# A change to a kernel

A Trainium2 kernel in Tile. Each change is traced through the code before it is run; then its result is given, and at the end why.

## The inputs

From the reference program:

~~~python
D_MODEL = 2048
BATCH = 1
SEQ = 256
DEPTH = 1
CHUNK = 64
NORM_EPS = 1e-6
N_ADA = 6
A_HEADS = 8
A_HEAD_DIM = 128
A_WIDTH = A_HEADS * A_HEAD_DIM
IDX_HEADS = 16
IDX_DIM = 64
TOPK_MAX = 256
Q_BLOCK = 64
B_HEADS = 8
B_HEAD_DIM = 128
B_WIDTH = B_HEADS * B_HEAD_DIM
PEER_HEADS = 8
PEER_N_KEYS = 128
PEER_N_EXPERTS = PEER_N_KEYS * PEER_N_KEYS
PEER_KEY_DIM = 256
PEER_HALF = PEER_KEY_DIM // 2
PEER_TOPK = 16
PEER_TOKEN_BLOCK = 128
IN_WIDTHS = (A_WIDTH, A_WIDTH, A_WIDTH, IDX_HEADS * IDX_DIM, IDX_DIM, IDX_HEADS,
             B_WIDTH, B_WIDTH, B_WIDTH, B_WIDTH, D_MODEL, D_MODEL)
IN_WIDTH = 3 * A_WIDTH + IDX_HEADS * IDX_DIM + IDX_DIM + IDX_HEADS + 4 * B_WIDTH + 2 * D_MODEL
kernel_name = "hybrid_dsa_hgrn2_peer_adaln_block"
_drawn_inputs = setup_inputs
def setup_inputs(seed: int = 0) -> dict:
    key = jax.random.key(seed)
    ks = jax.random.split(key, 20)
    f32 = jnp.float32
    nrm = lambda k, shape, s: jax.random.normal(k, shape, f32) * s
    return {
        "x": nrm(ks[0], (BATCH, SEQ, D_MODEL), 1.0),
        "c": nrm(ks[1], (BATCH, D_MODEL), 1.0),
        "w_ada": nrm(ks[2], (DEPTH, D_MODEL, N_ADA * D_MODEL), 0.5 * D_MODEL ** -0.5),
        "b_ada": nrm(ks[3], (DEPTH, N_ADA * D_MODEL), 0.01),
        "norm_mix": 1.0 + nrm(ks[4], (DEPTH, D_MODEL), 0.01),
        "norm_ffn": 1.0 + nrm(ks[5], (DEPTH, D_MODEL), 0.01),
        "w_in": nrm(ks[6], (DEPTH, D_MODEL, IN_WIDTH), D_MODEL ** -0.5),
        "lb_logits": nrm(ks[7], (DEPTH + 1, B_WIDTH), 0.5),
        "hgrn_gain": 1.0 + nrm(ks[8], (DEPTH, B_HEAD_DIM), 0.01),
        "w_up_a": nrm(ks[9], (DEPTH, A_WIDTH, D_MODEL), A_WIDTH ** -0.5),
        "w_up_b": nrm(ks[10], (DEPTH, B_WIDTH, D_MODEL), B_WIDTH ** -0.5),
        "w_out": nrm(ks[11], (DEPTH, D_MODEL, D_MODEL), D_MODEL ** -0.5),
        "peer_w_q": nrm(ks[12], (DEPTH, D_MODEL, PEER_HEADS * PEER_KEY_DIM), D_MODEL ** -0.5),
        "peer_keys": nrm(ks[13], (DEPTH, PEER_HEADS, 2, PEER_N_KEYS, PEER_HALF), PEER_HALF ** -0.5),
        "peer_u": nrm(ks[14], (DEPTH, PEER_N_EXPERTS, D_MODEL), D_MODEL ** -0.5),
        "peer_v": nrm(ks[15], (DEPTH, PEER_N_EXPERTS, D_MODEL), PEER_HEADS ** -0.5),
        "final_norm": 1.0 + nrm(ks[16], (D_MODEL,), 0.01),
    }
def setup_inputs(seed=0):
    import zlib
    import numpy as np
    out = dict(_drawn_inputs(seed))
    spreads = {}
    factors = {'b_ada': 5.448,
     'norm_mix': 8.0,
     'norm_ffn': 64.0,
     'lb_logits': 7.901,
     'hgrn_gain': 39.548,
     'final_norm': 33.161}
    for name, (base, spread) in spreads.items():
        noise = np.random.default_rng([zlib.crc32(name.encode()), seed]).standard_normal(out[name].shape)
        drawn = base * np.exp(spread * noise) if base else spread * noise
        out[name] = __import__('jax').numpy.asarray(drawn.astype(out[name].dtype))
    for name, factor in factors.items():
        out[name] = (out[name] * factor).astype(out[name].dtype)
    return out
~~~

## The kernel

This version passes the check below. Parts that the changes do not touch are left out, as marked.

~~~python
from collections import deque
from contextlib import ExitStack
import concourse.bass as bass
import concourse.tile as tile
from concourse import mybir
from concourse.masks import make_identity
F32 = mybir.dt.float32
F32R = mybir.dt.float32r
# ... lines 9 to 14 stand in the diff
PSUM = bass.MemoryType.PSUM
DRAM = bass.MemoryType.DRAM
P = 128
T = 256
D = 2048
KT = D // P
NH = 8
EPS = 1e-6
IDX_SCALE = (64 * 16) ** -0.5
ATT_SCALE = 128 ** -0.5
NOT_ADMISSIBLE = -3.0e38
TAKEN = -3.4e38
BETWEEN = -3.2e38
# ... lines 28 to 33 stand in the diff
        self.raw_pools = raw_pools
        self.ahead = ahead
        self.todo = deque()
        self.loaded = deque()
        self.ready = deque()
        self.n = 0
        self.nraw = 0
        self.pin = None
        self.pool_every = 0
    def add(self, aps):
        self.todo.extend(aps)
    def raw(self, ap):
# ... lines 46 to 49 left out
        if self.pin:
            self.pin(i)
        return t
    def load(self):
        self.loaded.append(self.raw(self.todo.popleft()))
    def _split(self):
        if not self.loaded:
            self.load()
        raw = self.loaded.popleft()
# ... lines 59 to 63 left out
        eng = self.nc.gpsimd if on_pool else self.nc.vector
        i = eng.tensor_sub(lo, raw, hi.bitcast(F32))
        if self.pin and self.n <= 4:
            self.pin(i)
        self.ready.append((hi, lo))
    def next(self):
        while (self.todo or self.loaded) and len(self.ready) <= self.ahead:
            self._split()
        return self.ready.popleft()
def build(tc, a):
    nc = tc.nc
    root = ExitStack()
    const = root.enter_context(tc.tile_pool(name="const", bufs=1))
    raws = root.enter_context(tc.tile_pool(name="raws", bufs=3))
    his = root.enter_context(tc.tile_pool(name="his", bufs=3))
    los = root.enter_context(tc.tile_pool(name="los", bufs=3))
    hpool = root.enter_context(tc.tile_pool(name="hpool", bufs=2))
    psum = root.enter_context(tc.tile_pool(name="psum", bufs=8, space=PSUM))
    dram = root.enter_context(tc.tile_pool(name="dram", bufs=1, space=DRAM))
    def bank(name="bank"):
        return psum.tile([P, 512], F32, tag="bank", name=name)
    def mm(out, lhsT, rhs, start, stop):
        return nc.tensor.matmul(out, lhsT, rhs, start=start, stop=stop, skip_group_check=True)
    feed = Feed(nc, [raws], his, los, ahead=2)
    ident = const.tile([P, P], F32, name="ident")
    make_identity(nc, ident)
    eps_col = const.tile([P, 1], F32, name="eps_col")
# ... lines 91 to 93 left out
    mod = const.tile([P, 6, KT], F32, name="mod")
# ... lines 95 to 101 left out
    more = p1.enter_context(tc.tile_pool(name="more", bufs=2))
    feed.raw_pools = [raws, more, raws, more, raws]
# ... lines 104 to 106 left out
    small = ctx1.enter_context(tc.tile_pool(name="small", bufs=1))
# ... lines 108 to 124 left out
    feed.pin = tc.keep_in_program_order
# ... lines 126 to 130 left out
    cond = small.tile([P, D], F32, name="cond")
    warm = const.tile([P, 1], F32, name="warm")
# ... lines 133 to 139 left out
    pin = tc.keep_in_program_order
# ... lines 141 to 145 left out
        for _ in range(n):
# ... lines 147 to 149 left out
    for c0, c1, on_act in ((0, 1024, 0), (1024, 2048, 0), (2048, 3072, 1), (3072, 3584, 0), (3584, 4096, 1)):
# ... lines 151 to 167 left out
    def split(hi, lo, v, lo_eng=None):
        nc.scalar.activation(hi, v, AF.Copy)
        (lo_eng or nc.vector).tensor_sub(lo, v, hi.bitcast(F32))
# ... lines 171 to 187 left out
    def products(out, whi, wlo, w0, rh, rl, start, stop, after=None):
        w = slice(w0, w0 + 128)
        if after is None:
            i = mm(out, whi[:, w], rh, start, False)
        else:
            with tc.issue_after(after.ins):
                i = mm(out, whi[:, w], rh, start, False)
        mm(out, whi[:, w], rl, False, False)
        mm(out, wlo[:, w], rh, False, stop)
        return i
    def ada_rest(sections):
        for sec in sections:
            for m in range(KT):
                for u in range(2):
                    ada_dot(dots[:, 16 * (sec - 2) + m, u:u + 1], feed.raw(a["w_ada2"][sec - 2, m, u]), 1024 * u)
                    yield 1200
            d = dots[:, 16 * (sec - 2):16 * (sec - 1), :]
            nc.vector.tensor_add(mod[:, sec, :], d[:, :, 0], d[:, :, 1])
            nc.vector.tensor_add(mod[:, sec, :], mod[:, sec, :], bada[:, sec, :])
            if sec == 4:
                nc.vector.tensor_mul(mod[:, sec, :], mod[:, sec, :], cols[:, 1, :])
            have.add(sec)
            yield 200
    class Behind:
        def __init__(self, width=1):
            self.width = width
            self.waiting = deque()
            self.jobs = deque()
            self.budget = 0.0
        def add(self, *jobs):
            self.waiting.extend(jobs)
        def _fill(self):
            while self.waiting and len(self.jobs) < self.width:
                self.jobs.append(self.waiting.popleft())
        def run(self, ns):
            self.budget = min(self.budget, 0.0) + ns
            self._fill()
            for job in list(self.jobs):
                while self.budget > 0:
                    try:
                        cost = next(job)
                    except StopIteration:
                        self.jobs.remove(job)
                        self._fill()
                        break
                    if cost is LATER:
                        break
                    self.budget -= cost
        def finish(self):
            while self.jobs or self.waiting:
                self.run(1e9)
# ... lines 239 to 261 stand in the diff
        out = ps[:, :T]
        total = nunits * 8
        for u in range(nunits):
            whi, wlo = feed.next()
            for kk in range(8):
                k = u * 8 + kk
                products(out, whi, wlo, kk * 128, rh[:, k, :], rl[:, k, :], k == 0, k == total - 1)
            tick(main, side)
        return out
    def stacked_block(main, side):
        ps = bank("ps_w")
        for u in range(2):
            whi, wlo = feed.next()
            for kk in range(8):
                k, w = u * 8 + kk, slice(kk * 128, kk * 128 + 128)
                mm(ps, whi[:, w], h2(k).rearrange("p z t -> p (z t)"), k == 0, False)
                mm(ps[:, T:], wlo[:, w], h2(k, 0), False, k == KT - 1)
            tick(main, side)
        return ps
    def s_block(rh, rl, main, side):
        ps = [bank(f"ps_s{tt}") for tt in range(2)]
        for u in range(8):
            whi, wlo = feed.next()
            for kk in range(2):
                k = 2 * u + kk
                w = slice(kk * 512, kk * 512 + 512)
                for tt in range(2):
                    ts = slice(tt * 128, tt * 128 + 128)
                    mm(ps[tt], rh[:, k, ts], whi[:, w], k == 0, False)
                    mm(ps[tt], rl[:, k, ts], whi[:, w], False, False)
                    mm(ps[tt], rh[:, k, ts], wlo[:, w], False, k == KT - 1)
            tick(main, side)
        return ps
    def units_of(src, blocks):
        feed.add([src[b, u] for b in blocks for u in range(src.shape[1])])
    dsa = big(name="dsa")
    qi = dsa[:, 0:2048].rearrange("p (h t) -> p h t", h=NH)
# ... lines 299 to 306 left out
    qa = qk[:, 0:2048].rearrange("p (h t) -> p h t", h=NH)
    ka = qk[:, 2048:4096].rearrange("p (h t) -> p h t", h=NH)
# ... lines 309 to 326 left out
    feed.pool_every = 3
    h1_tile(0)
    step = 0
    for c, ks in enumerate(CHUNKS):
        for s in range(3):
            banks = [bank(f"set{s}_{b}") for b in range(8)]
            for k in ks:
# ... lines 334 to 340 left out
                units = [feed.next(), feed.next()]
                if step in makes:
                    h1_tile(makes[step])
                for b in range(16):
                    whi, wlo = units[b // 8]
# ... lines 346 to 353 left out
            for i, (ps, dst) in enumerate(zip(banks, into[s])):
                parts = [(dst, ps)] if not isinstance(dst, tuple) else [
# ... lines 356 to 373 left out
    def index_scores():
        ps = bank("ps_wi")
        for tt in range(2):
# ... lines 377 to 380 left out
        for tt in range(2):
            s = 128 * (tt + 1)
            tq = slice(tt * 128, tt * 128 + 128)
            for h2 in range(8):
                ps = bank("ps_dots")
                pv = ps.rearrange("p (z t) -> p z t", z=2)
# ... lines 387 to 408 left out
        ps = bank("ps_lg").rearrange("p (z t) -> p z t", z=2)
# ... lines 410 to 419 left out
        nc.vector.tensor_reduce(mx, l, axis=AX.X, op=ALU.max, negate=True)
# ... lines 421 to 452 left out
    AHEAD = 4
# ... lines 454 to 461 left out
        ps = s_block(hh, hl, *W_A)
        for tt in range(2):
# ... lines 464 to 472 left out
    def recurrence():
        zt = big(name="zt")
        keep = zt[:, 0:1024]
# ... lines 476 to 484 left out
        nc.gpsimd.iota(ti, pattern=[[1, P]], base=0, channel_multiplier=0)
        nc.gpsimd.iota(si, pattern=[[0, P]], base=0, channel_multiplier=1)
# ... lines 487 to 509 left out
        for half in range(2):
            nc.scalar.activation(heads(qr, half), heads(qr, half), AF.Silu)
        for half in range(2):
# ... lines 513 to 518 left out
        for half in range(2):
# ... lines 520 to 524 left out
        for half in range(2):
# ... lines 526 to 544 left out
            last = v[:, :, 0, 63:64].to_broadcast([P, 8, 64])
# ... lines 546 to 563 left out
            hv = lambda t_: t_.rearrange("p (h z l) -> p h z l", h=4, z=2)
# ... lines 565 to 581 left out
            todo = deque()
# ... lines 583 to 611 left out
            for i in range(2):
                pso = bank("ps_r").rearrange("p (h t) -> p h t", h=2)
                for z in range(2):
                    h = 2 * i + z
                    e0 = (4 * half + h) * 128
                    av = at[:, h, :, :].rearrange("p z t -> p (z t)")
# ... lines 618 to 637 left out
        ps = s_block(hh, hl, *W_A)
        for tt in range(2):
# ... lines 640 to 644 left out
    feed.pool_every = 0
# ... lines 646 to 677 left out
    x2d = dram.tile([P, 2, D], F32, name="x2d")
# ... lines 679 to 681 left out
    while 4 not in have:
# ... lines 683 to 685 left out
    def turn(q):
        for tt in range(2):
# ... lines 688 to 690 left out
            turned.append((x2t[:, tt, 512 * q:512 * q + 512], ps))
    def turned_out():
        while turned:
            dst, ps = turned.pop()
            nc.scalar.activation(dst, ps, AF.Copy)
    for n in range(KT):
        o = w_block(2, mixh, mixl, *W_Y)
        if n == KT - 2:
            ada_bg.finish()
        nc.vector.scalar_tensor_tensor(x2[:, n, :], o, mod[:, 2, n:n + 1], xr[:, n, :],
                                       op0=ALU.mult, op1=ALU.add)
        nc.scalar.activation(sq2[:, n, :], x2[:, n, :], AF.Square)
        if 0 < n < KT - 2:
            nc.gpsimd.tensor_add(sq2[:, 0, :], sq2[:, 0, :], sq2[:, n, :])
        if n in ON_POOL:
            nc.scalar.activation(sq2[:, n, :], x2[:, n, :], AF.Copy, scale=mod[:, 4, n:n + 1])
# ... lines 707 to 709 left out
    ps_ms = bank("ps_ms2")
    for i, n in enumerate((0, KT - 2, KT - 1)):
        mm(ps_ms[:, :T], ones_mean, sq2[:, n, :], i == 0, i == 2)
    turn(2)
    turn(3)
    rs2 = small.tile([P, T], F32, tag="rs", name="rs2")
    nc.scalar.activation(rs2, ps_ms[:, :T], AF.Sqrt, bias=eps_col)
    nc.vector.reciprocal(rs2, rs2)
    h2s = [hpool.tile([P, 8, 2, T], F32R, tag="h", name="h2") for _ in range(2)]
    def h2(k, z=slice(0, 2)):
        return h2s[k // 8][:, k % 8, z, :]
    def lower(n):
        pin(nc.vector.scalar_tensor_tensor(h2(n, 1), sq2[:, n, :], mod[:, 3, n:n + 1],
                                           h2(n, 0).bitcast(F32), op0=ALU.add, op1=ALU.subtract))
    for n in range(KT):
        t1 = sq2[:, n, :]
        if n in ON_POOL:
            nc.gpsimd.tensor_mul(t1, t1, rs2)
        else:
            pin(nc.vector.scalar_tensor_tensor(t1, x2[:, n, :], mod[:, 4, n:n + 1], rs2, op0=ALU.mult, op1=ALU.mult))
        nc.scalar.activation(h2(n, 0), t1, AF.Identity, bias=mod[:, 3, n:n + 1])
        if n > 1:
            lower(n - 2)
    lower(KT - 2)
    lower(KT - 1)
    turned_out()
    nc.gpsimd.dma_start(x2d, x2t)
    ctx1.close()
# ... lines 738 to 748 stand in the diff
    keys = rp.tile([P, 16, 128], F32, name="keys")
# ... lines 750 to 757 stand in the diff
            for f in range(2):
                mm(ps[:, tt, f, :], qT[:, f, tt * 128:(tt + 1) * 128], keys[:, 2 * h + f, :], True, True)
        s = r2.tile([P, 2, 2, 128], F32, name="s_rt")
        nc.scalar.activation(s, ps, AF.Copy)
        yield 100
        topS = r2.tile([P, 2, 2, 16], F32, name="topS")
        topI = r2.tile([P, 2, 2, 16], U32, name="topI")
        best = r2.tile([P, 2, 16], F32, name="best")
        pos = r2.tile([P, 2, 16], U32, name="pos")
        for tt in range(2):
            for f in range(2):
                v, ix = topS[:, tt, f, :], topI[:, tt, f, :]
                s2 = r2.tile([P, 128], F32, name="s2_rt")
                nc.vector.max(v[:, 0:8], s[:, tt, f, :])
                nc.vector.max_index(ix[:, 0:8], v[:, 0:8], s[:, tt, f, :])
                nc.vector.match_replace(s2, v[:, 0:8], s[:, tt, f, :], TAKEN)
                nc.vector.max(v[:, 8:16], s2)
                nc.vector.max_index(ix[:, 8:16], v[:, 8:16], s2)
# ... lines 776 to 778 left out
            nc.vector.tensor_tensor(cd,
                                    topS[:, tt, 0, :].rearrange("p (a o) -> p a o", o=1).to_broadcast([P, 16, 16]),
                                    topS[:, tt, 1, :].rearrange("p (o b) -> p o b", o=1).to_broadcast([P, 16, 16]),
                                    op=ALU.add)
            v, ix = best[:, tt, :], pos[:, tt, :]
            c2 = r2.tile([P, 256], F32, name="c2")
            nc.vector.max(v[:, 0:8], cf)
            nc.vector.max_index(ix[:, 0:8], v[:, 0:8], cf)
            nc.vector.match_replace(c2, v[:, 0:8], cf, TAKEN)
            yield 1340
            nc.vector.max(v[:, 8:16], c2)
            nc.vector.max_index(ix[:, 8:16], v[:, 8:16], c2)
            yield 670
        g = gates.tile([P, 2, 16], F32, name="gate")
        gs = r2.tile([P, 2, 1], F32, name="gs")
        nc.vector.tensor_sub(g, best, best[:, :, 0:1].to_broadcast([P, 2, 16]))
        nc.scalar.activation(g, g, AF.Exp)
        ab = r2.tile([P, 2, 2, 16], U32, name="ab")
        abf = r2.tile([P, 2, 2, 16], F32, name="abf")
        topF = r2.tile([P, 2, 2, 16], F32, name="topF")
        nc.vector.tensor_scalar(ab[:, :, 0, :], pos, 4, None, op0=ALU.logical_shift_right)
        nc.vector.tensor_scalar(ab[:, :, 1, :], pos, 15, None, op0=ALU.bitwise_and)
# ... lines 801 to 803 left out
        nc.vector.tensor_reduce(gs, g, axis=AX.X, op=ALU.add)
        nc.vector.reciprocal(gs, gs)
        nc.vector.tensor_mul(g, g, gs.to_broadcast([P, 2, 16]))
        eq = r2.tile([P, 4, 16, 16], F32, name="eq")
        nc.vector.tensor_tensor(
            eq, abf.rearrange("p z f (s o) -> p (z f) s o", o=1).to_broadcast([P, 4, 16, 16]),
            iota.rearrange("p (y o b) -> p y o b", y=1, o=1).to_broadcast([P, 4, 16, 16]), op=ALU.is_equal)
        yield 1400
        nc.vector.tensor_mul(eq, eq, topF.rearrange("p z f (o b) -> p (z f) o b", o=1)
                             .to_broadcast([P, 4, 16, 16]))
        yield 1100
        ij = r2.tile([P, 2, 2, 16], F32, name="ij")
        nc.vector.tensor_reduce(ij.rearrange("p z f s -> p (z f) s"), eq, axis=AX.X, op=ALU.add)
        at = r2.tile([P, 2, 2, 16], F32, name="at")
        addr = gates.tile([P, 2, 16], U32, name="addr")
        i_, j_, d_, w_ = ij[:, :, 0, :], ij[:, :, 1, :], at[:, :, 0, :], at[:, :, 1, :]
        nc.vector.tensor_sub(d_, i_, j_)
        nc.vector.tensor_scalar(w_, d_, 0.0, 128.0, op0=ALU.is_lt, op1=ALU.mult)
        nc.vector.tensor_add(d_, d_, w_)
# ... lines 823 to 834 stand in the diff
            whi, wlo = feed.next()
            for kk in range(8):
                k = u * 8 + kk
                products(ps[:, :T], whi, wlo, kk * 128, h2(k, 0), h2(k, 1), k == 0, k == KT - 1)
            tick(main, side)
        return ps[:, :T]
    def w_pair():
        pss = [bank("ps_w"), bank("ps_w")]
        for u in range(2):
            two = [feed.next(), feed.next()]
            for kk in range(8):
                k = u * 8 + kk
                for ps, (whi, wlo) in zip(pss, two):
                    products(ps[:, :T], whi, wlo, kk * 128, h2(k, 0), h2(k, 1), k == 0, k == KT - 1)
        return [ps[:, :T] for ps in pss]
    bg.width = 1
    for h in range(NH):
        qT = r2.tile([P, 2, T], F32, name="qT", bufs=NH)
        pair = w_pair() if h == 0 else None
        for f in range(2):
            nc.scalar.activation(qT[:, f, :], pair[f] if pair else q_block(900, 0), AF.Copy)
# ... lines 856 to 977 stand in the diff
        else:
            pin(nc.vector.tensor_add(x, x, y))
        pin(nc.scalar.activation(junk[:, q, :], x, AF.Square, accum_out=ss[:, tt, q:q + 1]))
    def weigh(eng, tt, q):
        pin(eng.tensor_mul(part(ye, tt, q), part(xe, tt, q), frow[:, 512 * q:512 * q + 512]))
    def scale_out(eng, tt, q):
        y, r = part(ye, tt, q), ss[:, tt, 4:5]
        if eng is nc.scalar:
            pin(nc.scalar.activation(y, y, AF.Copy, scale=r))
        else:
            pin(eng.tensor_scalar(y, y, r, None, op0=ALU.mult))
        pin(nc.sync.dma_start(part(a["out"].rearrange("z p d -> p z d"), tt, q), y))
    def root_mean(tt):
        r = ss[:, tt, 4:5]
        pin(nc.vector.tensor_reduce(r, ss[:, tt, 0:4], axis=AX.X, op=ALU.add))
# ... lines 993 to 1023 stand in the diff
    import numpy as np
    f = {k: np.asarray(v) for k, v in inp.items()}
    asc = np.ascontiguousarray
    def col(v):
        return asc(v.reshape(-1, 128).T)
    def t_blocks(w, kt):
        n = w.shape[1] // 128
        u = kt // 8
        return asc(w.reshape(u, 8, 128, n, 128).transpose(3, 0, 2, 1, 4).reshape(n, u, 128, 1024))
    def s_blocks(w):
        n = w.shape[1] // 512
        return asc(w.reshape(8, 2, 128, n, 512).transpose(3, 0, 2, 1, 4).reshape(n, 8, 128, 1024))
    r = {}
    r["xT"] = asc(f["x"][0].T.reshape(16, 128, 256).transpose(1, 0, 2))
    r["c"] = asc(f["c"])
    r["cols"] = asc(np.stack([col(f["norm_mix"][0]), col(f["norm_ffn"][0])], 1))
    r["final"] = asc(f["final_norm"].reshape(1, 2048))
    r["bada"] = asc(f["b_ada"][0].reshape(6, 16, 128).transpose(2, 0, 1))
    r["lbl"] = asc(f["lb_logits"].reshape(2, 8, 128).transpose(2, 0, 1))
    r["gain"] = asc(f["hgrn_gain"][0].reshape(128, 1))
    wa = f["w_ada"][0].T.reshape(6, 16, 128, 2048)
    r["w_ada1"] = asc(wa[1::-1].transpose(1, 0, 2, 3))
    r["w_ada2"] = asc(wa[2:].reshape(4, 16, 128, 2, 1024).transpose(0, 1, 3, 2, 4))
    w = f["w_in"][0]
    cut = np.cumsum([0, 1024, 1024, 1024, 1024, 64, 16, 1024, 1024, 1024, 1024, 2048, 2048])
    qa, ka, va, qi, ki, wi, qb, fb, ib, gb, g_a, g_b = [w[:, cut[i]:cut[i + 1]] for i in range(12)]
    sets = np.concatenate([qi, qa[:, :896], ki, wi, wi, wi, wi, ka, fb[:, :768], qa[:, 896:], gb[:, 768:896],
                           fb[:, 768:], qb, gb[:, :768]], 1)
    r["w_sets"] = asc(sets.reshape(16, 128, 3, 2, 1024).transpose(2, 0, 3, 1, 4))
    r["w_t"] = t_blocks(np.concatenate([gb[:, 896:], g_a, g_b], 1), 16)
    r["w_s"] = s_blocks(np.concatenate([va, ib], 1))
    r["w_up"] = asc(np.stack([t_blocks(f["w_up_a"][0], 8)[:, 0], t_blocks(f["w_up_b"][0], 8)[:, 0]]))
    r["w_out"] = t_blocks(f["w_out"][0], 16)
    r["w_q"] = t_blocks(f["peer_w_q"][0], 16)
    r["keys"] = asc(f["peer_keys"][0].reshape(16, 128, 128).transpose(2, 0, 1))
    u = f["peer_u"][0].reshape(128, 128, 2, 8, 128)
# ... lines 1060 to 1067 stand in the diff
    import concourse.bacc as bacc
    from concourse.bass_utils import run_bass_kernel_spmd
    arrays = layout(inputs)
    nc = bacc.Bacc("TRN2", target_bir_lowering=False, num_devices=1)
    aps = {n: nc.dram_tensor(n, v.shape, mybir.dt.from_np(v.dtype), kind="ExternalInput").ap()
           for n, v in arrays.items()}
    aps["out"] = nc.dram_tensor("out", (2, 128, 2048), F32, kind="ExternalOutput").ap()
    with tile.TileContext(nc, schedule_with_timeline_sim=True) as tc:
        build(tc, aps)
    r = run_bass_kernel_spmd(nc, [arrays], core_ids=[0])
    return r.results[0]["out"].reshape(1, 256, 2048)
~~~

## The check

Each version is built for the chip and then run in the instruction-level simulator with its race detector on. The run must end, and the outputs must be finite and agree with the reference within bounds. A version can fail by a data race, a semaphore race, a deadlock, NaN or inf, wrong values, a read of memory that it has not written, or a refusal by the build. The simulator fills memory that was never written with NaN and refuses most reads of bytes that still belong to an earlier tile. Tile gives a tile its slot at its first write; tiles of one tag take their slots in the order in which the code first writes them, while other ready work may be reordered; a deadlock over slots is found when the kernel is built.

## Change 1, to the kernel above

~~~diff
--- before.py
+++ after.py
@@ -9,6 +9,7 @@
 BF16 = mybir.dt.bfloat16
 U8 = mybir.dt.uint8
 U32 = mybir.dt.uint32
+I32 = mybir.dt.int32
 AF = mybir.ActivationFunctionType
 ALU = mybir.AluOpType
 AX = mybir.AxisListType
@@ -28,6 +29,15 @@
 MASKED = -1.0e30
 LEVELS = (64, 32, 16, 8, 4, 2, 1)
 LATER = object()
+NS = 120
+SLOTS = 86
+OVER = 16
+END0 = 70
+BEGIN1 = 14
+RING = 72
+J_ROUTED = 36
+J_TILE = (64, 106)
+J_LISTS = 121
 class Feed:
     def __init__(self, nc, raw_pools, hi, lo, ahead):
         self.nc, self.hi_pool, self.lo_pool = nc, hi, lo
@@ -239,23 +249,29 @@
             self.budget = 0.0
     gtab = [dram.tile([P, 128 * 128], F32, name=f"gtab{tt}") for tt in range(2)]
     zeros_d = dram.tile([P, 1024], F32, name="zeros_d")
+    hid = dram.tile([P, 129 * T], F32, name="hid")
     def clear_table():
         z = raws.tile([P, 1024], F32, tag="raw", name="zeros")
         nc.gpsimd.memset(z, 0.0)
-        nc.sync.dma_start(zeros_d, z)
-        yield
-        yield
+        pin(nc.sync.dma_start(zeros_d, z))
+        pin(nc.sync.dma_start(hid[:, 128 * T:], z[:, 0:T]))
+        for _ in range(32):
+            yield
         for c in range(16):
             for tt in range(2):
-                nc.sync.dma_start(gtab[tt][:, 1024 * c:1024 * c + 1024], zeros_d)
+                pin(nc.sync.dma_start(gtab[tt][:, 1024 * c:1024 * c + 1024], zeros_d))
+                yield
                 yield
     clearing = clear_table()
+    gbg = Behind()
+    state = {"j": 0}
     ada_bg, bg = Behind(), Behind(3)
     ada_bg.add(ada_rest((2, 4, 3)))
     have = set()
     def tick(main, side):
         next(clearing, None)
         bg.run(main)
+        gbg.run(1400)
         ada_bg.run(side)
     def w_block(nunits, rh, rl, main, side, kbase=0):
         ps = bank("ps_w")
@@ -738,11 +754,20 @@
     p1.close()
     feed.raw_pools = [raws]
     pa = ExitStack()
-    alo = pa.enter_context(tc.tile_pool(name="alo", bufs=1, reuse_waits="tile")).tile([P, 64, T], F32, name="alo")
-    lows = pa.enter_context(tc.tile_pool(name="lows", bufs=2, reuse_waits="tile"))
-    gates = pa.enter_context(tc.tile_pool(name="gates", bufs=4, reuse_waits="tile"))
-    gld = pa.enter_context(tc.tile_pool(name="gld", bufs=2, reuse_waits="tile"))
-    first = pa.enter_context(tc.tile_pool(name="first", bufs=1, reuse_waits="tile"))
+    kp = pa.enter_context(tc.tile_pool(name="keep", bufs=1, reuse_waits="tile"))
+    late = kp.tile([P, 128 - NS, T], F32, name="late")
+    vidx = kp.tile([P, SLOTS + 1], U32, name="vidx")
+    hidx = kp.tile([P, SLOTS + 1], U32, name="hidx")
+    bad = kp.tile([P, 1], I32, name="bad")
+    pu = ExitStack()
+    lists = pu.enter_context(tc.tile_pool(name="lists", bufs=1, reuse_waits="tile"))
+    fl = lists.tile([P, 2, NS], F32, name="fl")
+    tcol = lists.tile([P, 1], F32, name="tcol")
+    nc.gpsimd.iota(tcol, pattern=[[0, 1]], base=0, channel_multiplier=1, allow_small_or_imprecise_dtypes=True)
+    hid0 = pu.enter_context(tc.tile_pool(name="hid0", bufs=1, reuse_waits="tile")).tile([P, RING, 128], F32, name="hid0")
+    hid1 = [pu.enter_context(tc.tile_pool(name="hid1", bufs=1, reuse_waits="tile")).tile([P, NS // 2, 128], F32, name="hid1a")]
+    lows = pu.enter_context(tc.tile_pool(name="lows", bufs=2, reuse_waits="tile"))
+    gates = pu.enter_context(tc.tile_pool(name="gates", bufs=NH, reuse_waits="tile"))
     route = ExitStack()
     rp = route.enter_context(tc.tile_pool(name="route", bufs=1, reuse_waits="tile"))
     r2 = route.enter_context(tc.tile_pool(name="route2", bufs=2, reuse_waits="tile"))
@@ -750,8 +775,15 @@
     nc.gpsimd.dma_start(keys, a["keys"])
     iota = rp.tile([P, 16], F32, name="iota")
     nc.gpsimd.iota(iota, pattern=[[1, 16]], base=0, channel_multiplier=0, allow_small_or_imprecise_dtypes=True)
-    tcol = rp.tile([P, 1], F32, name="tcol")
-    nc.gpsimd.iota(tcol, pattern=[[0, 1]], base=0, channel_multiplier=1, allow_small_or_imprecise_dtypes=True)
+    heads_done = []
+    def scatter(h, tt):
+        g, addr = heads_done[h]
+        for slot in range(16):
+            i = nc.gpsimd.indirect_dma_start(
+                out=gtab[tt].rearrange("p (x o) -> (p x) o", o=1),
+                out_offset=bass.IndirectOffsetOnAxis(ap=addr[:, tt, slot:slot + 1], axis=0),
+                in_=g[:, tt, slot:slot + 1], in_offset=None, compute_op=ALU.add)
+            pin(i)
     def route_head(h, qT):
         ps = bank("ps_sc").rearrange("p (z f n) -> p z f n", z=2, f=2)
         for tt in range(2):
@@ -823,12 +855,11 @@
         nc.vector.tensor_scalar(w_, j_, 128.0, tcol, op0=ALU.mult, op1=ALU.add)
         nc.vector.scalar_tensor_tensor(addr, d_, 16384.0, w_, op0=ALU.mult, op1=ALU.add)
         yield 1700
-        for slot in range(16):
-            for tt in range(2):
-                nc.gpsimd.indirect_dma_start(
-                    out=gtab[tt].rearrange("p (x o) -> (p x) o", o=1),
-                    out_offset=bass.IndirectOffsetOnAxis(ap=addr[:, tt, slot:slot + 1], axis=0),
-                    in_=g[:, tt, slot:slot + 1], in_offset=None, compute_op=ALU.add)
+        heads_done.append((g, addr))
+        scatter(h, 0)
+        if h == NH - 1:
+            for hh_ in range(NH):
+                scatter(hh_, 1)
     def q_block(main, side):
         ps = bank("ps_w")
         for u in range(2):
@@ -856,122 +887,283 @@
         if h == 0:
             units_of(a["w_u"], range(128))
         bg.add(route_head(h, qT))
-    ahi = None
-    def hidden(j):
-        return alo[:, j, :] if j < 64 else ahi[:, j - 64, :]
+    def rows_of(tt, j, n):
+        if tt == 0:
+            return hid0[:, j % RING:j % RING + n, :]
+        return hid1[j // (NS // 2)][:, j % (NS // 2):j % (NS // 2) + n, :]
     def u_evac(j, ps):
         low = lows.tile([P, T], F32, name="low")
         nc.scalar.activation(low, ps[:, T:], AF.Copy)
         nc.vector.tensor_add(low, low, ps[:, :T])
-        nc.scalar.activation(hidden(j), low, AF.Gelu)
-    pb = ExitStack()
-    J_ROUTED = 36
-    for j in range(128):
-        if j == J_ROUTED:
-            bg.finish()
-            route.close()
-            ahi = pb.enter_context(tc.tile_pool(name="ahi", bufs=1, reuse_waits="tile")).tile(
-                [P, 64, T], F32, name="ahi")
-        if j == 120:
-            feed.add([a["w_v"][jj, hf] for jj in range(126) for hf in range(2)])
-            feed.add([a["w_v"][126, 0], a["w_v"][126, 1], a["w_v"][127, 1]])
-        u_evac(j, stacked_block(1100, 0))
-    bg.finish()
-    gloaded = deque()
-    def load_gates(n):
-        if n < 64:
-            t = gld.tile([P, 2, 2, 128], F32, name="gates")
+        if j < NS:
             for tt in range(2):
-                nc.gpsimd.dma_start(t[:, tt], gtab[tt][:, 256 * n:256 * n + 256])
-            gloaded.append(t)
-    def apply_gates(n):
-        if n < 64:
-            half = alo if n < 32 else ahi
-            hv = half[:, 2 * n % 64:2 * n % 64 + 2, :].rearrange("p j (z t) -> p j z t", z=2)
-            nc.vector.tensor_mul(hv, hv, gloaded.popleft().rearrange("p z j t -> p j z t"))
-    load_gates(0)
-    load_gates(1)
-    apply_gates(0)
-    pc_ = ExitStack()
-    av = hpool.tile([P, KT, T], F32R, tag="h", name="av")
-    xw = hpool.tile([P, 4, 1024], F32, tag="h", name="xw")
-    cond = xw[:, 0:2, :].rearrange("p s k -> p (s k)")
-    nc.gpsimd.dma_start(cond, a["c"].to_broadcast([P, D]))
-    def last_gate():
+                nc.scalar.activation(rows_of(tt, j, 1)[:, 0, :], low[:, tt * 128:tt * 128 + 128], AF.Gelu)
+        else:
+            nc.scalar.activation(late[:, j - NS, :], low, AF.Gelu)
+        state["j"] = j + 1
+    hid_v = hid.rearrange("p (j t) -> p j t", t=T)
+    def gating(tt):
+        queue = nc.sync if tt == 0 else nc.gpsimd
+        loaded = deque()
+        def load(n):
+            if 4 * n < NS:
+                t = gld.tile([P, 4, 128], F32, name="gl")
+                pin(queue.dma_start(t, gtab[tt][:, 512 * n:512 * n + 512]))
+                loaded.append(t)
+        while state["j"] < J_TILE[tt]:
+            yield LATER
+        load(0)
+        load(1)
+        yield LATER
+        yield LATER
+        for n in range(NS // 4):
+            while state["j"] < 4 * n + 4:
+                yield LATER
+            r = rows_of(tt, 4 * n, 4)
+            pin(nc.vector.tensor_mul(r, r, loaded.popleft()))
+            load(n + 2)
+            pin(nc.vector.tensor_reduce(fl[:, tt, 4 * n:4 * n + 4], r, axis=AX.X, op=ALU.max,
+                                        apply_absolute_value=True))
+            pin(nc.sync.dma_start(hid_v[:, 4 * n:4 * n + 4, tt * 128:tt * 128 + 128], r))
+            yield 1300
+    def make_lists():
+        w1 = lambda n, name, dt=F32: lists.tile([P, n], dt, name=name)
+        iota_n = w1(128, "iota_n")
+        nc.gpsimd.iota(iota_n, pattern=[[1, 128]], base=0, channel_multiplier=0, allow_small_or_imprecise_dtypes=True)
+        rev = w1(NS, "rev")
+        nc.vector.tensor_scalar(rev, iota_n[:, 0:NS], -1.0, 128.0, op0=ALU.mult, op1=ALU.add)
+        while state["j"] < J_LISTS:
+            yield LATER
+        b = lists.tile([P, 2, NS], F32, name="b")
+        sel = lists.tile([P, 3, NS], F32, name="sel")
+        key = w1(NS, "key")
+        pin(nc.vector.tensor_scalar(b, fl, 0.0, None, op0=ALU.is_gt))
+        any_, b0, both = sel[:, 0, :], sel[:, 1, :], sel[:, 2, :]
+        nc.vector.tensor_copy(b0, b[:, 0, :])
+        nc.vector.tensor_mul(both, b[:, 0, :], b[:, 1, :])
+        nc.vector.tensor_tensor(any_, b[:, 0, :], b[:, 1, :], op=ALU.max)
+        nc.vector.scalar_tensor_tensor(key, b0, 256.0, rev, op0=ALU.mult, op1=ALU.add)
+        nc.vector.scalar_tensor_tensor(key, both, -128.0, key, op0=ALU.mult, op1=ALU.add)
+        nc.vector.tensor_mul(key, key, any_)
+        yield 1800
+        cnt = w1(4, "cnt")
+        nc.vector.tensor_reduce(cnt[:, 0:3], sel, axis=AX.X, op=ALU.add)
+        ob = w1(2, "ob")
+        t1 = w1(4, "t1")
+        nc.vector.tensor_scalar(ob[:, 0:1], cnt[:, 0:1], float(SLOTS), 0.0, op0=ALU.subtract, op1=ALU.max)
+        nc.vector.tensor_scalar(t1[:, 0:1], cnt[:, 0:1], float(SLOTS + OVER), None, op0=ALU.is_gt)
+        nc.vector.tensor_scalar(t1[:, 1:2], cnt[:, 1:2], float(END0), None, op0=ALU.is_gt)
+        nc.vector.tensor_sub(cnt[:, 3:4], cnt[:, 1:2], cnt[:, 2:3])
+        nc.vector.tensor_scalar(t1[:, 2:3], cnt[:, 3:4], float(BEGIN1), None, op0=ALU.is_lt)
+        nc.vector.tensor_reduce(ob[:, 1:2], t1[:, 0:3], axis=AX.X, op=ALU.add)
+        tri = w1(128, "tri")
+        ones_ = w1(128, "ones_l")
+        nc.vector.tensor_scalar(tri, iota_n, tcol, None, op0=ALU.is_gt)
+        nc.vector.memset(ones_, 1.0)
+        ps = bank("ps_list")
+        mm(ps[:, 0:2], tri, ob, True, True)
+        mm(ps[:, 2:4], ones_, ob, True, True)
+        yield 2000
+        R = (SLOTS + OVER + 7) // 8
+        lst = w1(8 * R, "lst")
+        w = w1(8 * R, "w")
+        hf = w1(8 * R, "hf")
+        vf = w1(8 * R, "vf")
+        hbase = w1(1, "hbase")
+        vbase = w1(1, "vbase")
+        nc.vector.tensor_scalar(hbase, tcol, 129.0, 128.0, op0=ALU.mult, op1=ALU.add)
+        nc.vector.tensor_scalar(vbase, tcol, 16384.0, None, op0=ALU.add)
+        def decode(c0, c1):
+            l, ww, h_, v_ = lst[:, c0:c1], w[:, c0:c1], hf[:, c0:c1], vf[:, c0:c1]
+            nc.vector.tensor_scalar(h_, l, 128.0, -128.0, op0=ALU.is_gt, op1=ALU.mult)
+            nc.vector.tensor_add(ww, l, h_)
+            nc.vector.tensor_scalar(h_, ww, 128.0, -128.0, op0=ALU.is_gt, op1=ALU.mult)
+            nc.vector.tensor_add(ww, ww, h_)
+            c1 = min(c1, SLOTS)
+            ww, v_ = w[:, c0:c1], vf[:, c0:c1]
+            nc.vector.tensor_scalar(hidx[:, c0:c1], ww, -1.0, hbase, op0=ALU.mult, op1=ALU.add)
+            nc.vector.tensor_scalar(v_, ww, 1.0, -128.0, op0=ALU.max, op1=ALU.mult)
+            nc.vector.tensor_scalar(vidx[:, c0:c1], v_, vbase, None, op0=ALU.add)
+        for r in range(R):
+            m = lst[:, 8 * r:8 * r + 8]
+            nc.vector.max(m, key)
+            nc.vector.match_replace(key, m, key, 0.0)
+            yield 650
+            if r == 2:
+                decode(0, 24)
+                yield 1700
+        decode(24, 8 * R)
+        yield 1900
+        off = w1(4, "off")
+        nc.vector.tensor_copy(off, ps[:, 0:4])
+        pos = w1(OVER, "pos")
+        nc.vector.tensor_scalar(pos, iota_n[:, 0:OVER], off[:, 0:1], None, op0=ALU.add)
+        wp = lists.tile([P, OVER, 2], BF16, name="wp")
+        wo = w[:, SLOTS:SLOTS + OVER]
+        nc.vector.tensor_copy(wp[:, :, 0], wo)
+        nc.vector.tensor_scalar(wp[:, :, 1], wo, 0.0, tcol, op0=ALU.is_gt, op1=ALU.mult)
+        fb = w1(1, "fb")
+        nc.vector.tensor_scalar(fb, off[:, 2:3], 128.0, off[:, 3:4], op0=ALU.is_gt, op1=ALU.add)
+        nc.vector.tensor_copy(bad, fb)
+        yield 1500
+        ps2 = bank("ps_over")
+        for k in range(OVER):
+            oh = lists.tile([P, 128], BF16, name="oh", bufs=2)
+            nc.vector.tensor_scalar(oh, iota_n, pos[:, k:k + 1], None, op0=ALU.is_equal)
+            mm(ps2[:, 0:2], oh, wp[:, k, :], k == 0, k == OVER - 1)
+            if k % 4 == 3:
+                yield 1200
+        wpo = w1(4, "wpo")
+        nc.vector.tensor_copy(wpo[:, 0:2], ps2[:, 0:2])
+        nc.vector.tensor_scalar(wpo[:, 2:3], wpo[:, 1:2], 129.0, 128.0, op0=ALU.mult, op1=ALU.add)
+        nc.vector.tensor_sub(hidx[:, SLOTS:SLOTS + 1], wpo[:, 2:3], wpo[:, 0:1])
+        nc.vector.tensor_scalar(wpo[:, 3:4], wpo[:, 0:1], 1.0, -128.0, op0=ALU.max, op1=ALU.mult)
+        nc.vector.tensor_scalar(wpo[:, 1:2], wpo[:, 1:2], 16384.0, None, op0=ALU.add)
+        nc.vector.tensor_add(vidx[:, SLOTS:SLOTS + 1], wpo[:, 3:4], wpo[:, 1:2])
+        yield 500
+    gated = dram.tile([1, D], F32, name="gated")
+    def late_gates():
+        for n in range(NS // 4, 32):
+            ts = [gld.tile([P, 4, 128], F32, name="gl") for _ in range(2)]
+            for tt in range(2):
+                pin(nc.gpsimd.dma_start(ts[tt], gtab[tt][:, 512 * n:512 * n + 512]))
+            while state["j"] < 4 * n + 4:
+                yield LATER
+            for tt in range(2):
+                r = late[:, 4 * n - NS:4 * n - NS + 4, tt * 128:tt * 128 + 128]
+                pin(nc.vector.tensor_mul(r, r, ts[tt]))
+                yield 650
+    def last_gate(cond, aw):
         nc.scalar.activation(cond, cond, AF.Silu)
         yield 200
         for m in range(KT):
             for u in range(2):
-                w = xw[:, 2 + u, :]
-                nc.gpsimd.dma_start(w, a["w_ada2"][3, m, u])
+                w = aw.tile([P, 1024], F32, name="aw")
+                pin(nc.sync.dma_start(w, a["w_ada2"][3, m, u]))
                 nc.vector.scalar_tensor_tensor(w, w, 1.0, cond[:, 1024 * u:1024 * u + 1024], op0=ALU.mult,
                                                op1=ALU.mult, accum_out=dots[:, 48 + m, u:u + 1])
                 yield 1200
         nc.vector.tensor_add(mod[:, 5, :], dots[:, 48:64, 0], dots[:, 48:64, 1])
         nc.vector.tensor_add(mod[:, 5, :], mod[:, 5, :], bada[:, 5, :])
-        while state["v"] < 66:
-            yield 1200
-        nc.gpsimd.dma_start(gated.rearrange("o (n p) -> p (o n)", p=P), mod[:, 5, :])
-        nc.gpsimd.dma_start(grow, gated.to_broadcast([P, D]))
-        nc.gpsimd.dma_start(frow, a["final"].to_broadcast([P, D]))
-    gated = dram.tile([1, D], F32, name="gated")
-    done = alo.rearrange("p j t -> p (j t)")
-    xe = done[:, 0:2 * D].rearrange("p (z d) -> p z d", z=2)
-    ye = done[:, 2 * D:4 * D].rearrange("p (z d) -> p z d", z=2)
-    grow, frow = done[:, 4 * D:5 * D], done[:, 5 * D:6 * D]
-    junk = done[:, 6 * D:7 * D].rearrange("p (q d) -> p q d", q=4)
-    outs = [[bank(f"out{tt}{q}") for q in range(4)] for tt in range(2)]
-    state = {"v": 0}
-    def a_split(j):
-        if j == 0:
-            ah, al = first.tile([P, T], F32R, name="a0h"), first.tile([P, T], F32R, name="a0l")
+        nc.scalar.dma_start(gated.rearrange("o (n p) -> p (o n)", p=P), mod[:, 5, :])
+    pb = ExitStack()
+    for j in range(128):
+        if j == J_ROUTED:
+            bg.finish()
+            route.close()
+            hid1.append(pb.enter_context(tc.tile_pool(name="hid1b", bufs=1, reuse_waits="tile")).tile(
+                [P, NS // 2, 128], F32, name="hid1b"))
+            gld = pb.enter_context(tc.tile_pool(name="gld", bufs=2, reuse_waits="tile"))
+            aw = pb.enter_context(tc.tile_pool(name="aw", bufs=2, reuse_waits="tile"))
+            cond = pb.enter_context(tc.tile_pool(name="cond2", bufs=1, reuse_waits="tile")).tile([P, D], F32, name="cond")
+            nc.scalar.dma_start(cond, a["c"].to_broadcast([P, D]))
+            ada_bg.add(last_gate(cond, aw))
+            gbg.add(gating(0), gating(1), late_gates())
+            bg.add(make_lists())
+        u_evac(j, stacked_block(1400, 700))
+    gbg.finish()
+    ada_bg.finish()
+    bg.finish()
+    pb.close()
+    pu.close()
+    pv = ExitStack()
+    vraw = pv.enter_context(tc.tile_pool(name="vraw", bufs=5, reuse_waits="tile"))
+    hraw = pv.enter_context(tc.tile_pool(name="hraw", bufs=5, reuse_waits="tile"))
+    vparts = pv.enter_context(tc.tile_pool(name="vparts", bufs=3, reuse_waits="tile"))
+    aparts = pv.enter_context(tc.tile_pool(name="aparts", bufs=3, reuse_waits="tile"))
+    misc = pv.enter_context(tc.tile_pool(name="misc", bufs=1, reuse_waits="tile"))
+    grow = misc.tile([P, D], F32, name="grow")
+    frow = misc.tile([P, D], F32, name="frow")
+    xe = hpool.tile([P, 2, D], F32, tag="h", name="xe")
+    ye = hpool.tile([P, 2, D], F32, tag="h", name="ye")
+    v_rows = a["w_v"].rearrange("j p d -> (j p) d")
+    hid_rows = hid.rearrange("p (j t) -> (p j) t", t=T)
+    def fetch(item):
+        kind, n, tiles = item
+        v = vraw.tile([P, D], F32, name="v")
+        if kind == "rows":
+            h = hraw.tile([P, T], F32, name="hr")
+            for t_, rows, ix in ((h, hid_rows, hidx), (v, v_rows, vidx)):
+                pin(nc.gpsimd.indirect_dma_start(
+                    out=t_, out_offset=None, in_=rows,
+                    in_offset=bass.IndirectOffsetOnAxis(ap=ix[:, n:n + 1], axis=0)))
         else:
-            ah, al = av[:, 2 * (j % 4), :], av[:, 2 * (j % 4) + 1, :]
-        split(ah, al, hidden(j))
-        return ah, al
-    def v_products(tt, q, unit, a2, j):
-        t, w = slice(tt * 128, tt * 128 + 128), slice((q % 2) * 512, (q % 2) * 512 + 512)
-        (whi, wlo), (ah, al) = unit, a2
-        keep = pin if j > 125 else (lambda i: i)
-        keep(mm(outs[tt][q], ah[:, t], whi[:, w], j == 0, False))
-        keep(mm(outs[tt][q], ah[:, t], wlo[:, w], False, False))
-        keep(mm(outs[tt][q], al[:, t], whi[:, w], False, j == 127))
-    early = done[:, 7 * D:7 * D + 1024]
-    avf = av.rearrange("p k t -> p (k t)")
-    bg.add(last_gate())
-    nxt = a_split(0)
-    for j in range(126):
-        if j % 2 == 0:
-            load_gates(j // 2 + 2)
-            apply_gates(j // 2 + 1)
-        a2 = nxt
-        nxt = a_split(j + 1)
-        state["v"] = j
-        if j > 2:
-            bg.run(500)
-        if j >= 90 and j % 8 == 0 and j < 122:
-            z, h = divmod(j // 8 - 12, 2)
-            pin(nc.sync.dma_start(xe[:, z, 1024 * h:1024 * h + 1024], x2d[:, z, 1024 * h:1024 * h + 1024]))
-        if j == 122:
-            pin(nc.sync.dma_start(early, a["w_v"][127, 0]))
-        if j == 124:
-            extra = [avf[:, 2048 + 1024 * z:3072 + 1024 * z] for z in range(2)]
-            split(*extra, early)
+            pin(nc.sync.dma_start(v, a["w_v"][n]))
+            if n >= NS:
+                h = late[:, n - NS, :]
+            else:
+                h = hraw.tile([P, T], F32, name="hr")
+                pin(nc.sync.dma_start(h, hid[:, n * T:n * T + T]))
+        return v, h, tiles
+    def parts_of(fetched):
+        v, h, tiles = fetched
+        vh = vparts.tile([P, D], F32R, name="vh")
+        vl = vparts.tile([P, D], F32R, name="vl")
+        ap = aparts.tile([P, 2, T], F32R, name="ap")
+        t = slice(128 * tiles[0], 128 * tiles[-1] + 128)
+        split(ap[:, 0, t], ap[:, 1, t], h[:, t])
         for hf in range(2):
-            unit = feed.next()
-            for tt in range(2):
-                for q in (2 * hf, 2 * hf + 1):
-                    v_products(tt, q, unit, a2, j)
-    bg.finish()
-    last = [nxt, a_split(127)]
-    pin(nc.scalar.activation(warm, eps_col, AF.Sqrt))
-    units = [feed.next(), extra, feed.next(), feed.next()]
+            c = slice(1024 * hf, 1024 * hf + 1024)
+            split(vh[:, c], vl[:, c], v[:, c])
+        return vh, vl, ap, tiles
+    def v_products(out, tt, q, parts, start, stop, keep=lambda i: i):
+        vh, vl, ap, _ = parts
+        t, w = slice(tt * 128, tt * 128 + 128), slice(512 * q, 512 * q + 512)
+        keep(mm(out, ap[:, 0, t], vh[:, w], start, False))
+        keep(mm(out, ap[:, 0, t], vl[:, w], False, False))
+        keep(mm(out, ap[:, 1, t], vh[:, w], False, stop))
+    def second_product(items):
+        outs = [[bank(f"out{tt}{q}") for q in range(4)] for tt in range(2)]
+        fresh = {(tt, q) for tt in range(2) for q in range(4)}
+        AHEAD = 4
+        got = deque(fetch(i) for i in items[:AHEAD])
+        todo = deque(items[AHEAD:])
+        def more():
+            if todo:
+                got.append(fetch(todo.popleft()))
+        nxt = parts_of(got.popleft())
+        more()
+        for n in range(len(items) - 2):
+            now, nxt = nxt, parts_of(got.popleft())
+            more()
+            k = len(items) - 34 + 4 * 4 - n
+            if k % 4 == 0 and 0 <= k < 16:
+                z, h = divmod(k // 4, 2)
+                pin(nc.sync.dma_start(xe[:, z, 1024 * h:1024 * h + 1024], x2d[:, z, 1024 * h:1024 * h + 1024]))
+            for hf in range(2):
+                for tt in now[3]:
+                    for q in (2 * hf, 2 * hf + 1):
+                        v_products(outs[tt][q], tt, q, now, (tt, q) in fresh, False)
+                        fresh.discard((tt, q))
+        last = [nxt, parts_of(got.popleft())]
+        finish(outs, last)
+    def plan():
+        one = [("rows", n, (0,)) for n in range(BEGIN1)]
+        two = [("rows", n, (1,)) for n in range(END0, SLOTS)]
+        single = []
+        while one or two:
+            for l in (one, two):
+                if l:
+                    single.append(l.pop(0))
+        double = [("rows", n, (0, 1)) for n in range(BEGIN1, END0)] + [("rows", SLOTS, (0, 1))]
+        dense = [("all", n, (0, 1)) for n in range(NS, 128)]
+        step = (len(double) + 4) // 5
+        for i in range(4):
+            double.insert(step * (i + 1) + i, dense[2 + i])
+        items, acc = dense[:2], 0.0
+        for d in double:
+            items.append(d)
+            acc += len(single) / len(double)
+            while acc >= 1.0 and single:
+                items.append(single.pop(0))
+                acc -= 1.0
+        return items + single + dense[6:]
     def part(t_, tt, q):
         return t_[:, tt, 512 * q:512 * q + 512]
-    def gated_sum(tt, q):
+    def gated_sum(outs, last, junk, tt, q):
         x, y = part(xe, tt, q), part(ye, tt, q)
-        for j in (126, 127):
-            v_products(tt, q, units[2 * (q // 2) + j - 126], last[j - 126], j)
+        for n in range(2):
+            v_products(outs[tt][q], tt, q, last[n], False, n == 1, pin)
         pin(nc.vector.tensor_mul(y, outs[tt][q], grow[:, 512 * q:512 * q + 512]))
         if tt == 0:
             pin(nc.gpsimd.tensor_add(x, x, y))
@@ -993,31 +1185,38 @@
         pin(nc.scalar.activation(r, r, AF.Sqrt, bias=eps_col, scale=1.0 / D))
     def inverse(tt):
         pin(nc.vector.reciprocal(ss[:, tt, 4:5], ss[:, tt, 4:5]))
-    gated_sum(0, 0)
-    for q in range(1, 4):
-        gated_sum(0, q)
-        weigh(nc.vector, 0, q - 1)
-    weigh(nc.gpsimd, 0, 3)
-    gated_sum(1, 0)
-    root_mean(0)
-    gated_sum(1, 1)
-    inverse(0)
-    weigh(nc.gpsimd, 1, 0)
-    scale_out(nc.scalar, 0, 0)
-    scale_out(nc.scalar, 0, 1)
-    gated_sum(1, 2)
-    weigh(nc.gpsimd, 1, 1)
-    gated_sum(1, 3)
-    weigh(nc.gpsimd, 1, 2)
-    scale_out(nc.vector, 0, 2)
-    weigh(nc.vector, 1, 3)
-    root_mean(1)
-    scale_out(nc.vector, 0, 3)
-    inverse(1)
-    for q, eng in enumerate((nc.vector, nc.scalar, nc.vector, nc.vector)):
-        scale_out(eng, 1, q)
-    pc_.close()
-    pb.close()
+    def finish(outs, last):
+        pin(nc.scalar.activation(warm, eps_col, AF.Sqrt))
+        junk = vraw.tile([P, 4, 512], F32, tag="v", name="junk")
+        gated_sum(outs, last, junk, 0, 0)
+        for q in range(1, 4):
+            gated_sum(outs, last, junk, 0, q)
+            weigh(nc.vector, 0, q - 1)
+        weigh(nc.gpsimd, 0, 3)
+        gated_sum(outs, last, junk, 1, 0)
+        root_mean(0)
+        gated_sum(outs, last, junk, 1, 1)
+        inverse(0)
+        weigh(nc.gpsimd, 1, 0)
+        scale_out(nc.scalar, 0, 0)
+        scale_out(nc.scalar, 0, 1)
+        gated_sum(outs, last, junk, 1, 2)
+        weigh(nc.gpsimd, 1, 1)
+        gated_sum(outs, last, junk, 1, 3)
+        weigh(nc.gpsimd, 1, 2)
+        scale_out(nc.vector, 0, 2)
+        weigh(nc.vector, 1, 3)
+        root_mean(1)
+        scale_out(nc.vector, 0, 3)
+        inverse(1)
+        for q, eng in enumerate((nc.vector, nc.scalar, nc.vector, nc.vector)):
+            scale_out(eng, 1, q)
+    nc.sync.dma_start(grow, gated.to_broadcast([P, D]))
+    nc.sync.dma_start(frow, a["final"].to_broadcast([P, D]))
+    second_product(plan())
+    with tc.If(nc.values_load(bad[0:1, 0:1], min_val=0, max_val=1000) > 0):
+        second_product([("all", n, (0, 1)) for n in range(128)])
+    pv.close()
     pa.close()
     root.close()
 def layout(inp):
@@ -1060,8 +1259,7 @@
     jj, pp = np.arange(128)[:, None], np.arange(128)[None, :]
     u = u[(jj + pp) % 128, jj]
     r["w_u"] = asc(u.transpose(0, 2, 4, 3, 1)).reshape(128, 2, 128, 1024)
-    v = f["peer_v"][0].reshape(128, 128, 2, 1024)
-    r["w_v"] = asc(v[(jj + pp) % 128, jj].transpose(0, 2, 1, 3))
+    r["w_v"] = asc(f["peer_v"][0].reshape(128, 128, 2048)[(jj + pp) % 128, jj])
     return r
 def kernel(**inputs):
     import numpy as np
~~~

### Trace

1. The hunks, in order.
- Header: `I32`; constants `NS = 120`, `SLOTS = 86`, `OVER = 16`, `END0 = 70`, `BEGIN1 = 14`, `RING = 72`, `J_TILE = (64, 106)`, `J_LISTS = 121`.
- `clear_table`: new DRAM tile `hid` [128, 129·256], zero block at column 128·T, 32 yields before the `gtab` clears; `gbg` runs in `tick`.
- Pools: `keep` (`late`, `vidx`, `hidx`, `bad`), `lists`, `hid0` ring, `hid1`, `gates` with bufs=8.
- `scatter`: tile 0 per head, tile 1 after head 7, pinned.
- U loop: `rows_of`, `gating`, `make_lists` (banks `ps_list`, `ps_over`), `late_gates`, `last_gate` with pools `aw`, `cond2`, `gld`.
- V phase: `vraw`, `hraw`, `vparts`, `aparts`, `misc`, `xe`/`ye` on tag "h", indirect gathers, `plan`, `second_product`, 8 banks.
- `finish`; `tc.If` fallback on `bad`; `w_v` layout [128, 128, 2048].

2. SBUF in the U phase, per partition. `late` 8192 B, `hid0` 72·512 = 36864, `hid1a` 30720, `hid1b` 30720, `gld` 4096, `aw` 8192, `cond` 8192, `lists` about 9 KiB. Together with `lows` and `gates` this is about 138 KiB. The removed `alo` plus `ahi` held 128 KiB, plus `gld` 4 KiB and `first` 2 KiB. Growth is small.

3. SBUF in the V phase. `vraw` 5·8192, `hraw` 5·1024, `vparts` two tags × 3 × 8192 = 49152, `aparts` 6144, `misc` 16384, `keep` about 8900: about 124 KiB, below step 2. `xe` and `ye` are 16384 B each, the size of an `h2` tile, two slots; `xe` is first written in the loop, after the last `stacked_block` read of `h2s`.

4. Are the `gtab` clears traced before the scatters? The clears now need 32 + 64 = 96 ticks. Ticks come per weight unit; `w_t` has 33 blocks of 2 units, `w_s` 4 blocks of 8, `w_out` 16 of 2: 130 if all run through the ticking helpers. Those calls are partly left out. By the printed shapes the count suffices.

5. Does the ring overwrite an ungated row? `gating(0)` starts at a tick with `state["j"] == 64`, during block 64. First tick: two loads, `LATER`; second tick: `LATER`. In block 65 each tick has budget 1400: n=0 leaves 100, n=1 leaves −1200; the next tick has 200 and runs n=2. About one group of 4 rows per tick follows, 8 rows per block. Row 72 overwrites slot 0 at `u_evac(72)`; group 0 was stored in block 65. The gating catches up near j=74, and from then slot j−72 was stored long before. Since 72 is a multiple of 4, no group wraps; 60 is also a multiple of 4 for `hid1`.

6. When is `fl` complete? `gbg` has width 1. `gating(0)` ends only after n=29, which waits for `state["j"] >= 120`, so it ends in block 120. `gating(1)` therefore starts in block 120 at the earliest, although `J_TILE[1] = 106`. It then spends two `LATER` ticks and advances about one group per tick, so 30 groups need about 30 ticks; only about 14 remain, the rest runs in `gbg.finish()`.

7. When is `fl` read? `make_lists` leaves its wait at `state["j"] >= 121`, in block 121, provided `bg` reaches it; after `bg.finish()` at j=36 it is the only job. It traces `tensor_scalar(b, fl, 0.0, None, op0=ALU.is_gt)` over the whole `fl` [128, 2, 120]. Is `fl[:, 1, :]` written by then? The width rests on `gbg = Behind()`, and `_fill` admits a job only while `len(self.jobs) < self.width`. No printed line sets `gbg.width`.
- Block 120, tick 1 (`j` = 120): `gating(0)` runs n=29. With budget left it stops, and `_fill` admits `gating(1)`; the loop over `list(self.jobs)` does not include it.
- Block 120, tick 2: `gating(1)` loads and yields `LATER`.
- Block 121, tick 1 (`j` = 121): `tick` calls `bg.run(main)` before `gbg.run(1400)`, and `make_lists` reads `fl`.
At that point no `tensor_reduce(fl[:, 1, ...])` has been traced. The only writer of `fl` is that reduce; no memset exists.

8. Does the scheduler repair this? Dependencies follow trace order: the later writes to `fl[:, 1, ...]` become write-after-read on the read, and both are pinned on VectorE in program order. So the read runs first on every schedule. `fl[:, 0, :]` is written, so the tile has its slot. `lists` is opened after `p1.close()` and `ctx1.close()`, so its bytes were most likely held by earlier tiles; the half `fl[:, 1, :]`, 480 B per partition, is unwritten by `fl`. Most reads of such bytes, this `is_gt` among them, are refused by the simulator.

9. Could the width be changed in a left-out line? `gbg` is a new name, and every new line stands in the diff; `bg.width = 1` concerns `bg`. `Behind.finish` may have one more line at 239, `self.budget = 0.0`, which leaves the width alone. The finding of step 7 stands.

10. Can the build refuse earlier? `ps_list` stays live from block 121 until `tensor_copy(off, ps[:, 0:4])`, about 13 yields of 650 plus decodes, across several `ps_w` banks: budget 1400 per tick, about 14000 ns, 10 ticks, 5 blocks; it holds one of the 8 slots meanwhile, and `u_evac` reads each `ps_w` at once. The two matmuls on `ps_list` both start and stop alone; the second clears bits, not data, as the Trainium skill page "PSUM — Partial Sum Buffer" states. `late_gates` takes two `gld` tiles with bufs=2 after `gating(1)` has consumed its own. In `gating`, `load(n + 2)` follows the multiply that frees the slot. `fetch` holds 4 ahead in 5 slots, and `junk` joins when `todo` is empty. GpSimd operands `x`, `y`, `frow` are SBUF.

11. Other build risks. `match_replace(key, m, key, 0.0)` in place, `apply_absolute_value`, U32 outputs with a pointer scalar, a scattered `nc.scalar.dma_start` into `gated`, pins and slot reuse inside `tc.If`, and `values_load`: the Trainium skill does not say whether the builder accepts these. They remain possible refusals that the printed lines do not decide.

12. Remaining indices. `hidx` = 129p + 128 − w gives block j for w = 128 − j and the zero block for w = 0. `vidx` = 16384 + p − 128·max(w, 1) = 128j + p, at most 16383. In `second_product`, k = len − 18 − n takes 12, 8, 4, 0, loading all four quarters of `xe`. `plan` ends on `dense[6:]`, both with tiles (0, 1).

13. Weighing. The read of `fl[:, 1, :]` before any write follows from the width of `gbg` and the wait of `make_lists` on `J_LISTS`, and holds on every schedule. A build refusal from step 11 would come first but is not shown by any line. The forecast is a refused read of unwritten memory at the `is_gt` on `fl`, with wrong values as the next most likely result.

Verdict before the run: it reads memory that it has not written, or goes out of bounds (chance of passing: 7 in 100).

### Result

The version read memory that it had not written, or went out of bounds.

~~~text
RuntimeError: Attempt to read data for sbuf tensor fl_9361 (id: 945) accessed memory that's potentially conflicting with
  - x2_8133 (line 115, 
~~~

## Why change 1 failed

Another version passed the same check. Against the failing version (the hunks that bear on the fault; 3 others are left out):

~~~diff
--- before.py
+++ after.py
@@ -37,7 +37,6 @@
 RING = 72
 J_ROUTED = 36
 J_TILE = (64, 106)
-J_LISTS = 121
 class Feed:
     def __init__(self, nc, raw_pools, hi, lo, ahead):
         self.nc, self.hi_pool, self.lo_pool = nc, hi, lo
@@ -264,14 +263,14 @@
                 yield
     clearing = clear_table()
     gbg = Behind()
-    state = {"j": 0}
+    state = {"j": 0, "gated": False}
     ada_bg, bg = Behind(), Behind(3)
     ada_bg.add(ada_rest((2, 4, 3)))
     have = set()
     def tick(main, side):
         next(clearing, None)
         bg.run(main)
-        gbg.run(1400)
+        gbg.run(1600)
         ada_bg.run(side)
     def w_block(nunits, rh, rl, main, side, kbase=0):
         ps = bank("ps_w")
@@ -926,13 +925,14 @@
                                         apply_absolute_value=True))
             pin(nc.sync.dma_start(hid_v[:, 4 * n:4 * n + 4, tt * 128:tt * 128 + 128], r))
             yield 1300
+        state["gated"] = tt == 1
     def make_lists():
         w1 = lambda n, name, dt=F32: lists.tile([P, n], dt, name=name)
         iota_n = w1(128, "iota_n")
         nc.gpsimd.iota(iota_n, pattern=[[1, 128]], base=0, channel_multiplier=0, allow_small_or_imprecise_dtypes=True)
         rev = w1(NS, "rev")
-        nc.vector.tensor_scalar(rev, iota_n[:, 0:NS], -1.0, 128.0, op0=ALU.mult, op1=ALU.add)
-        while state["j"] < J_LISTS:
+        nc.vector.tensor_scalar(rev, iota_n[:, 0:NS], -1.0, float(NS), op0=ALU.mult, op1=ALU.add)
+        while not state["gated"]:
             yield LATER
         b = lists.tile([P, 2, NS], F32, name="b")
         sel = lists.tile([P, 3, NS], F32, name="sel")
~~~

The message names `fl`, read while part of it still belongs to `x2`. The rule comes from the check: most reads of bytes that still belong to an earlier tile are refused.

The only writer of `fl` is `tensor_reduce(fl[:, tt, 4 * n:4 * n + 4], r, ...)` in `gating`. `gbg = Behind()` has width 1, so `gating(1)` is admitted only when `gating(0)` ends. Its last group, n=29, needs `state["j"]` to reach 120. In block 120, tick 1 ends `gating(0)`, and tick 2 loads and yields `LATER`. In block 121, `bg.run(main)` precedes `gbg.run(1400)`, `state["j"] < J_LISTS` is false, and `tensor_scalar(b, fl, 0.0, None, op0=ALU.is_gt)` is traced. No write of `fl[:, 1, :]`, 480 B per partition, precedes it. The message does not print the instruction, but this is the only read of `fl`.

The repair is a cure. It drops `J_LISTS`, sets `state["gated"] = tt == 1` after the last group, and waits with `while not state["gated"]`, so all 60 reduces are traced before the read. `gbg.run(1600)` only changes the pace, and the new constant in `rev` changes the keys, not the order of the read and the writes.

On a chip the tile-1 flags would come from stale bytes. Blocks that tile 1 needs could then be dropped, unless those bytes make `bad` fire the dense fallback (not run).

The trace in hindsight. The forecast was right. Step 7 decided it: width 1 and the wait of `make_lists` on `J_LISTS` put the read of `fl` before any write of `fl[:, 1, :]`.

Step 4 rested on left-out calls for its 130 ticks. Step 8 guessed that the bytes of `lists` belonged to an earlier tile, and the message confirms it by naming `x2`.

The result settles step 11: the build accepted the in-place `match_replace`, the U32 outputs, `values_load` and the `tc.If` body, and no printed hunk of the passing version removes them. The trace named no second fault. Whether the fallback branch executed is not shown.

To carry over. When one background generator reads a tile that another fills, and the reader waits on a loop counter instead of the writer's completion, run the job queue tick by tick. Use its width and call order, and confirm that every write is traced before the read.
